# A change to a kernel

A Trainium2 kernel in raw Bass. Each change is traced through the code before it is run; then its result is given, and at the end why.

## The inputs

From the reference program:

~~~python
D_MODEL = 1024
BATCH = 1
SEQ = 512
DEPTH = 2
HEAD_DIM = 64
N_TOK_HEADS = 12
TOK_W = N_TOK_HEADS * HEAD_DIM
N_MEM_HEADS = 4
MEM_W = N_MEM_HEADS * HEAD_DIM
MIX_W = TOK_W + MEM_W
N_MEM = 256
Q_BLOCK = 128
DECAY_LORA = 64
AAA_LORA = 64
GATE_LORA = 128
RWKV_SHIFT_W = 3 * TOK_W + DECAY_LORA + AAA_LORA + GATE_LORA
RWKV_IN_W = RWKV_SHIFT_W + MEM_W
FOX_IN_W = 4 * TOK_W + N_TOK_HEADS + MEM_W
N_EXPERTS = 64
TOP_K = 6
D_EXPERT = 256
D_SHARED = 256
ROUTED_SCALE = 2.5
EXPERT_BLOCK = 128
N_FOX_LAYERS = (DEPTH + 1) // 2
N_RWKV_LAYERS = DEPTH // 2
DEEPNORM_ALPHA = (2 * DEPTH) ** 0.25
DEEPNORM_BETA = (8 * DEPTH) ** -0.25
LN_EPS = 1e-5
GN_EPS = 64e-5
kernel_name = 'hybrid_fox_rwkv7_memxattn_moe_deepnorm'
~~~

The reference program's inputs, by name, type and shape:

~~~text
x: float32 [1, 512, 1024]
mem: float32 [1, 256, 1024]
mem_ln_g: float32 [1024]
mem_ln_b: float32 [1024]
w_mem_kv: float32 [1024, 512]
fox_w_in: float32 [1, 1024, 3340]
fox_b_f: float32 [1, 12]
rwkv_w_in: float32 [1, 1024, 2816]
rwkv_mu: float32 [1, 2560]
rwkv_w0: float32 [1, 768]
rwkv_w2: float32 [1, 64, 768]
rwkv_a0: float32 [1, 768]
rwkv_a2: float32 [1, 64, 768]
rwkv_g2: float32 [1, 128, 768]
rwkv_k_k: float32 [1, 768]
rwkv_k_a: float32 [1, 768]
rwkv_r_k: float32 [1, 12, 64]
rwkv_lnx_g: float32 [1, 768]
rwkv_lnx_b: float32 [1, 768]
w_out: float32 [2, 1024, 1024]
ln1_g: float32 [2, 1024]
ln1_b: float32 [2, 1024]
w_router: float32 [2, 1024, 64]
router_bias: float32 [2, 64]
w_exp_gate: float32 [2, 64, 1024, 256]
w_exp_up: float32 [2, 64, 1024, 256]
w_exp_down: float32 [2, 64, 256, 1024]
w_sh_gate: float32 [2, 1024, 256]
w_sh_up: float32 [2, 1024, 256]
w_sh_down: float32 [2, 256, 1024]
ln2_g: float32 [2, 1024]
ln2_b: float32 [2, 1024]
~~~

## The kernel

This version passes the check below. Parts that the changes do not touch are left out, as marked.

~~~python
from contextlib import ExitStack
import numpy as np
import concourse.bass as bass
from concourse import mybir
F32, BF16, F16, I32, U32 = mybir.dt.float32, mybir.dt.bfloat16, mybir.dt.float16, mybir.dt.int32, mybir.dt.uint32
ALU, ACT, AX = mybir.AluOpType, mybir.ActivationFunctionType, mybir.AxisListType
P = 128
D = 1024
T = 512
NT = T // P
KD = D // P
DEPTH = 2
# ... lines 13 to 22 left out
PAIRS = E // 2
# ... lines 24 to 26 left out
MAX_PASSES = PAIRS + T * TOPK // SLOTS
NOBODY = 4096
PASS_STEPS = 2
WSLOTS = 3
# ... lines 31 to 48 left out
class Chain:
    def __init__(self, eng, sem, start=0):
        self.eng, self.sem, self.n = eng, sem, start
    def inc(self, ins):
        ins.then_inc(self.sem, 1)
        self.n = self.n + 1
        return ins
    def __call__(self, ins):
        self.inc(ins)
        self.eng.wait_ge(self.sem, self.n)
class Phase(ExitStack):
    def __init__(self, nc):
        super().__init__()
        self.nc, self.sems = nc, []
    def sem(self, name):
        self.sems.append(self.nc.alloc_semaphore(name=name))
        return self.sems[-1]
    def __exit__(self, *what):
        if what[0] is None:
# ... lines 68 to 70 left out
def wait_from(eng, sem, value):
    if not (isinstance(value, int) and value <= 0):
        eng.wait_ge(sem, value)
def constants(K, scope):
    nc = K.nc
    def sb(name, shape, dt=F32):
        return scope.enter_context(nc.sbuf_tensor(name, shape, dt))
    K.ident = sb("ident", [P, P])
    K.before = sb("before", [P, P], BF16)
    K.ident16 = sb("ident16", [P, P], BF16)
    K.causal = sb("causal", [P, P], BF16)
    K.upto = sb("upto_f32", [P, P])
    K.ones = sb("ones_f32", [P, P])
    K.heads = sb("heads", [P, P])
    K.masks4 = sb("masks4", [P, 4 * P], BF16)
    K.level = sb("level", [P, 7, P], BF16)
    K.blocks = sb("blocks", [P, P // BW, BW], BF16)
    K.ones16 = sb("ones16", [P, P], BF16)
    K.iota_e = sb("iota_e", [P, E])
    K.iota_s = sb("iota_s", [P, LEVELS, 2, SLOTS], F16)
    K.even = sb("even", [P, MAX_PASSES // 2])
    K.iota_j = sb("iota_j", [P, TOPK])
    K.levels = sb("levels", [P, EXTRA])
    K.rev_e = sb("rev_e", [P, E])
    K.rev_col = sb("rev_col", [P, 1])
    K.rank_at = sb("rank_at", [P, E])
    K.is_sorted = sb("is_sorted", [P, 1])
    K.fixed_rank = sb("fixed_rank", [P, 1])
    K.e_col16 = sb("e_col16", [P, 1], BF16)
    K.slot_cols = sb("slot_cols", [P, NT, PAIRS, 4], BF16)
    K.rank = sb("rank", [P, NT, E])
    K.gates = sb("gates", [P, NT, TOPK])
    K.plan_pair = sb("plan_pair", [1, MAX_PASSES + 4], I32)
    K.plan_level = sb("plan_level", [1, MAX_PASSES + 4], I32)
    K.plan_slot = sb("plan_slot", [1, MAX_PASSES + 4], I32)
    K.plan_turn = sb("plan_turn", [1, MAX_PASSES + 4], I32)
    K.plan_end = sb("plan_end", [1, PAIRS], I32)
    K.plan_turns = sb("plan_turns", [1, 1], I32)
    K.plan_expert = sb("plan_expert", [1, E], I32)
    scratch = sb("iota_scratch", [P, T // 2], I32)
    K.constants_made = scope.enter_context(nc.semaphore("constants_made"))
    ranked = K.rank_at[:, 4:E].rearrange("p (i j k) -> p i j k", i=ROUNDS, k=2)
    def make(pool):
        step = Chain(pool, K.constants_made)
        step.inc(pool.memset(K.ident[:], 0.0))
        step.inc(pool.memset(K.before[:], 1.0))
        step.inc(pool.memset(K.ones16[:], 1.0))
        step.inc(pool.memset(K.ident16[:], 0.0))
        step.inc(pool.memset(K.causal[:], 0.0))
        step.inc(pool.memset(K.upto[:], 1.0))
        step.inc(pool.memset(K.ones[:], 1.0))
        step.inc(pool.memset(K.rank[:], -1.0))
        step(pool.memset(K.slot_cols[:], 0.0))
        step.inc(pool.affine_select(out=K.ident[:], in_=K.ident[:], compare_op=ALU.not_equal, fill=1.0, base=0,
                                    pattern=[[-1, P]], channel_multiplier=1))
        K.ident_made = step.n
        step.inc(pool.affine_select(out=K.ident16[:], in_=K.ident16[:], compare_op=ALU.not_equal, fill=1.0, base=0,
                                    pattern=[[-1, P]], channel_multiplier=1))
        step.inc(pool.affine_select(out=K.causal[:], in_=K.causal[:], compare_op=ALU.is_ge, fill=-1e30, base=0,
                                    pattern=[[-1, P]], channel_multiplier=1))
        step.inc(pool.affine_select(out=K.upto[:], in_=K.upto[:], compare_op=ALU.is_ge, fill=0.0, base=0,
                                    pattern=[[1, P]], channel_multiplier=-1))
        step.inc(pool.affine_select(out=K.before[:], in_=K.before[:], compare_op=ALU.is_ge, fill=0.0, base=-1,
# ... lines 134 to 175 left out
        K.all_made = step.n
    return make
class FirstPass:
    def __init__(self, K, L, scope):
        def sb(name, shape, dt):
            return scope.enter_context(K.nc.sbuf_tensor(f"first_{name}{L}", shape, dt, side="right"))
        def sem(name):
            return scope.enter_context(K.nc.semaphore(f"first_{name}{L}"))
        self.K = K
        self.x = sb("x", [P, D], F32)
        self.onehot = sb("onehot", [P, NT, 2, SLOTS], BF16)
        self.tok_f, self.tok, self.ahead = sb("tok_f", [P, 1], F32), sb("tok", [P, 1], I32), sb("ahead", [P, 3], I32)
        self.cleared, self.onehot_made, self.slots_made, self.tok_made, self.index_made, self.gathered = (
            sem(n) for n in ("cleared", "onehot_made", "slots_made", "tok_made", "index_made", "gathered"))
        self.slots = K.banks[6][:, 0:4]
    def one_hot(self, dve):
        K = self.K
# ... lines 193 to 212 left out
        K = self.K
# ... lines 214 to 220 left out
class SharedExpert:
    def __init__(self, K, L):
        self.room, self.gate_room = ExitStack(), ExitStack()
        scope = self.room
        self.hidden = scope.enter_context(K.nc.sbuf_tensor(f"sh_h{L}", [P, 2, T], F32, side="right"))
        self.src = K.in_["w_sh_down"][L].rearrange("(j p) d -> p j d", p=P)
        self.first = FirstPass(K, L, self.room)
        self.gate = self.gate_room.enter_context(K.nc.sbuf_tensor(f"w_shg{L}", [P, KD * FE], F32, side="right"))
        self.gate_src = K.in_["w_sh_gate"][L].rearrange("(p k) f -> p (k f)", k=KD)
        self.bias = self.gate_room.enter_context(K.nc.sbuf_tensor(f"router_bias{L}", [P, 1, E], F32, side="right"))
        self.bias_src = K.in_["router_bias"][L:L + 1, :].broadcast_to([P, E])
        self.bias_loaded = scope.enter_context(K.nc.semaphore(f"router_bias{L}_loaded"))
        self.loaded = scope.enter_context(K.nc.semaphore(f"w_shd{L}_loaded"))
        self.gate_loaded = scope.enter_context(K.nc.semaphore(f"w_shg{L}_loaded"))
# ... lines 235 to 240 left out
def routed_experts_tables(K, L, shared):
    nc, X, XT, ident = K.nc, K.X, K.XT, K.ident
    B = K.banks
    with Phase(nc) as scope:
        def sb(name, shape, dt=F32):
            return scope.enter_context(nc.sbuf_tensor(f"{name}{L}", shape, dt))
# ... lines 247 to 273 left out
        turn = sb("turn", [P, MAX_PASSES // 2])
# ... lines 275 to 285 left out
        steps = sem("steps")
        with nc.Block() as block:
# ... lines 288 to 354 left out
            def _(dve):
                step = Chain(dve, steps)
# ... lines 357 to 361 left out
                for t in range(NT):
                    step(dve.max(top[:, t, :], choose[:, t, :]))
                    last = dve.max_index(top_at[:, t, :], top[:, t, :], choose[:, t, :])
                    step.inc(last)
                dve.wait_ge(steps, step.n)
# ... lines 367 to 369 left out
                for t in range(NT):
                    step.inc(dve.tensor_tensor(hot4[:, t], top_f[:, t, 0:TOPK].unsqueeze(2).to_broadcast([P, TOPK, E]),
                                               K.iota_e[:].unsqueeze(1).to_broadcast([P, TOPK, E]), ALU.is_equal))
                dve.wait_ge(steps, step.n)
                for t in range(NT):
                    step.inc(dve.tensor_tensor(hotw4[:, t], hot4[:, t], K.iota_j[:].unsqueeze(2).to_broadcast([P, TOPK, E]), ALU.mult))
                dve.wait_ge(steps, step.n)
# ... lines 377 to 380 left out
                step.inc(dve.tensor_copy(placeT[:], B[6][0:E, :]))
                step.inc(dve.scalar_tensor_tensor(key_row[:, FIXED:E], B[7][0:E, E + FIXED:2 * E], float(E), K.rev_e[0:E, FIXED:E], ALU.mult, ALU.add))
# ... lines 383 to 399 left out
                with nc.allow_low_precision(reason="multiples of 512 up to 2560 are exact in bfloat16"):
                    step.inc(dve.tensor_scalar(K.slot_cols[:, :, :, 2:4], at.rearrange("p t (i a) -> p t i a", a=2), float(T), -float(T), ALU.mult, ALU.add))
                dve.wait_ge(ranked, 1)
                for t in range(NT):
                    step.inc(dve.scalar_tensor_tensor(K.rank[:, t, 0:E], B[5][:, t * E:(t + 1) * E], 1.0, mask[:, t, :], ALU.add, ALU.mult))
                dve.wait_ge(steps, step.n)
# ... lines 406 to 414 left out
                step(dve.tensor_scalar(turn[:], K.even[:], end[:, PAIRS - 1:PAIRS], None, ALU.is_lt))
                step(dve.tensor_reduce(gsum[:, 0, :], turn[:], AX.X, ALU.add))
                step.inc(dve.tensor_copy(K.plan_turns[:], gsum[0:1, 0, :]))
                step(dve.scalar_tensor_tensor(gsum[:, 1, :], gsum[:, 0, :], 2.0, end[:, PAIRS - 1:PAIRS], ALU.mult, ALU.subtract))
                step(dve.tensor_scalar(end[:, PAD_PAIR:PAIRS], end[:, PAD_PAIR:PAIRS], gsum[:, 1, :], None, ALU.add))
                step.inc(dve.tensor_copy(K.plan_end[:], end[0:1, :]))
# ... lines 421 to 429 left out
                for t in range(NT):
                    step.inc(dve.tensor_tensor(hotw4[:, t], hot4[:, t], score[:, t, :].unsqueeze(1).to_broadcast([P, TOPK, E]), ALU.mult))
                dve.wait_ge(plan_turned, 1)
                for q, table in enumerate((K.plan_pair, K.plan_slot, K.plan_level, K.plan_turn)):
                    step.inc(dve.tensor_copy(table[:], B[4][0:1, q * P:q * P + MAX_PASSES + 4]))
                dve.wait_ge(steps, step.n)
# ... lines 436 to 444 left out
def load_expert(K, sp, L, e, slot, a, m, third=None):
# ... lines 446 to 449 left out
def expert_loop(K, L, shared, out=None, next_weights=None):
    nc, B, ident = K.nc, K.banks, K.ident
    with Phase(nc) as scope:
        def sb(name, shape, dt=F32):
            return scope.enter_context(nc.sbuf_tensor(f"{name}{L}", shape, dt))
# ... lines 455 to 463 left out
        xg = [first.x[:], xt_room[:, D:2 * D]]
        xt = [xt_room[:, (2 + s) * D:(3 + s) * D].rearrange("p (k t) -> p k t", k=KD) for s in range(2)]
        y = [xt_room[:, 0:D], sb("y1", [P, D])[:]]
# ... lines 467 to 481 left out
        steps = sem("steps")
# ... lines 483 to 489 left out
        def loads(turn, w):
            return turn * 32 + (K.w_base[w] + 32)
        def held(eng, value):
            return value if isinstance(value, int) else eng.to_reg(value)
        def loop(eng, body):
# ... lines 495 to 497 left out
            with eng.Fori(1, turns) as turn:
                for u in range(2):
                    body(turn * 2 + u, u)
# ... lines 501 to 532 left out
        def turn_x(pe, s, n):
            pe.wait_ge(gathered[s], through(n, s))
            xk = xg[s].rearrange("p (q k) -> p k q", k=KD)
            for k in range(KD):
                ins = pe.transpose(B[k // 4][:, (k % 4) * P:(k % 4 + 1) * P], xk[:, k, :], ident[:])
                if k % 4 == 3:
                    ins.then_inc(x_turned, 1)
        def keep_xt(eng, s, n, half):
            eng.wait_ge(x_turned, 2 * n + 1 + half)
            dst = xt_room[:, (2 + s) * D + half * 512:(2 + s) * D + half * 512 + 512]
# ... lines 543 to 546 left out
        def gate_up(pe, s, n, turn, w):
# ... lines 548 to 550 left out
            for m, done in ((0, gate_done), (1, gate_up_done)):
                pe.wait_ge((K.w_gate, K.w_up)[m][w], loads(turn, w))
# ... lines 553 to 575 left out
        def down(pe, n, turn, w):
            pe.wait_ge(K.w_dn[w], loads(turn, w))
# ... lines 578 to 580 left out
            for half in range(2):
                for j in range(2):
                    for a in range(2):
                        at = j * D + half * 512
# ... lines 585 to 603 left out
        with nc.Block() as block:
            @block.sync
            def _(sp):
# ... lines 607 to 631 left out
                with sp.Fori(0, turns) as turn:
                    for u in range(WSLOTS):
                        refill(turn * WSLOTS + u, u)
# ... lines 635 to 661 left out
            def _(pe):
                turn_x(pe, 0, 0)
                slot_rows(pe, 1, 1)
                def one_pass(n, u):
                    early = isinstance(n, int)
                    slot = None if early and n == 0 else entry(pe, K.plan_slot, n, WSLOTS - 1)
                    turn = 0 if early else entry(pe, K.plan_turn, n, PAIRS // WSLOTS)
                    def from_slot(w):
                        gate_up(pe, u, n, turn, w)
# ... lines 671 to 675 left out
                        down(pe, n, turn, w)
# ... lines 677 to 714 left out
            def _(dve):
                step = Chain(dve, steps)
# ... lines 717 to 723 left out
                def one_pass(n, u):
                    step = Chain(dve, steps, start + n * PASS_STEPS)
# ... lines 726 to 738 left out
class Combination:
    def __init__(self, K, L, scope, shared, out, next_weights, room):
        def sem(name):
            return scope.sem(f"combine{L}_{name}")
        self.K, self.shared, self.out, self.next_weights = K, shared, out, next_weights
        self.rows = K.arena.rearrange("p (t j d) -> p t j d", t=NT, j=TOPK)
        self.y = K.y_rows.rearrange("(j t p) d -> t p j d", j=TOPK, p=P)
        self.diagonal = room[:, 0, :].rearrange("p (t j q) -> p t j q", t=NT, j=BY_TENSOR)
        self.down_room = room[:, 3, :]
        self.loaded_v = [sem(f"rows_v{t}") for t in range(NT)]
        self.loaded_t = [sem(f"rows_t{t}") for t in range(NT)]
        self.added, self.diagonals, self.summed, self.scaled, self.y_stored = (
# ... lines 751 to 757 stand in the diff
        if self.next_weights is not None:
            self.next_weights.begin(sp)
    def load(self, sp):
        K, ln = self.K, self.ln
        sp.wait_ge(self.y_stored, 1)
        for t in range(NT):
            sp.dma_start(self.rows[:, t, BY_VECTOR:TOPK], self.y[t][:, BY_VECTOR:TOPK]).then_inc(self.loaded_t[t], 16)
            sp.dma_start(self.rows[:, t, 0:BY_VECTOR], self.y[t][:, 0:BY_VECTOR]).then_inc(self.loaded_v[t], 16)
        if self.out is not None:
            for t in range(NT):
                sp.wait_ge(ln.done, 2 * (t + 1))
                sp.dma_start(self.out[0, t * P:(t + 1) * P, :], K.X[:, t, :]).then_inc(K.out_stored, 16)
            sp.wait_ge(K.out_stored, 16 * NT)
    def products(self, pe):
        B, shared = self.K.banks, self.shared
# ... lines 773 to 784 left out
        for t in range(NT):
# ... lines 786 to 792 left out
            if self.tiles is not None and t:
                self.tiles.turn(pe, self.ln, t - 1)
        if self.tiles is not None:
            self.tiles.turn(pe, self.ln, NT - 1)
    def sums(self, dve):
        K, X, B = self.K, self.K.X, self.K.banks
        step = Chain(dve, self.added)
        for t in range(NT):
            dve.tensor_scalar_mul(X[:, t, :], X[:, t, :], ALPHA).then_inc(self.scaled, 1)
        for t in range(NT):
            dve.wait_ge(self.loaded_v[t], 16)
            dve.wait_ge(self.scaled, t + 1)
            for j in range(BY_VECTOR):
                step(dve.scalar_tensor_tensor(X[:, t, :], self.rows[:, t, j, :], K.gates[:, t, j:j + 1], X[:, t, :],
                                              ALU.mult, ALU.add))
# ... lines 808 to 815 stand in the diff
    def scale(self, act):
        K = self.K
        for t in range(NT):
            for j in range(BY_TENSOR):
                act.activation(self.diagonal[:, t, j, :], K.ident[:], ACT.Copy,
                               scale=K.gates[:, t, BY_VECTOR + j:BY_VECTOR + j + 1]).then_inc(self.diagonals, 1)
        for t in range(NT):
            self.ln.root(act, t)
            if self.tiles is not None and t:
                self.tiles.copy(act, t - 1)
        if self.tiles is not None:
            self.tiles.copy(act, NT - 1)
class LayerNorm:
    def __init__(self, K, scope, name, g, b, room=None):
        nc = K.nc
        self.src = (g, b)
        if room is not None:
            self.g, self.b = room[:, 0:D], room[:, D:2 * D]
        else:
            self.g = scope.enter_context(nc.sbuf_tensor(f"{name}_g", [P, D], F32))
            self.b = scope.enter_context(nc.sbuf_tensor(f"{name}_b", [P, D], F32))
        self.stats = scope.enter_context(nc.sbuf_tensor(f"{name}_stats", [P, 2, 6], F32))
        four = scope.enter_context(nc.sbuf_tensor(f"{name}_mv", [P, 4], F32))
        self.mv, self.eps, self.rstd = four[:, 0:2], four[:, 2:3], four[:, 3:4]
        self.loaded = scope.sem(f"{name}_loaded")
        self.steps = scope.sem(f"{name}_steps")
        self.normal = scope.sem(f"{name}_normal")
        self.rooted = scope.sem(f"{name}_rooted")
        self.done = scope.sem(f"{name}_done")
# ... lines 845 to 856 stand in the diff
        ins = dve.scalar_tensor_tensor(x, x, self.mv[:, 0:1], self.g[:], ALU.subtract, ALU.mult)
        ins.then_inc(self.normal, 1)
        dve.wait_ge(self.rooted, t + 1)
        step(dve.reciprocal(self.rstd, self.rstd))
        dve.wait_ge(self.normal, t + 1)
        dve.scalar_tensor_tensor(x, x, self.rstd, self.b[:], ALU.mult, ALU.add).then_inc(self.done, 2)
    def root(self, act, t):
# ... lines 864 to 880 stand in the diff
    def parts(self, t, half):
        dst = self.K.XT[:, 4 * half:4 * half + 4, t * P:(t + 1) * P]
        return dst, self.banks[2 * t + half][:].rearrange("p (q t) -> p q t", q=4)
    def copy(self, act, t):
        for half in range(2 if t < NT - 1 else 1):
            act.wait_ge(self.turned, 2 * t + half + 1)
            act.activation(*self.parts(t, half), ACT.Copy).then_inc(self.by_act, 1)
    def await_tile(self, eng, t):
        eng.wait_ge(self.by_act, min(2 * t + 2, 2 * NT - 1))
        if t == NT - 1:
            eng.wait_ge(self.by_dve, 1)
    def copy_last(self, dve):
        dve.wait_ge(self.turned, 2 * NT)
        dve.tensor_copy(*self.parts(NT - 1, 1)).then_inc(self.by_dve, 1)
class Turner:
    def __init__(self, K, scope, name, src, dst, n_tiles, n_blocks=KD, n_banks=4):
        self.n_banks = n_banks
        self.K, self.dst, self.n_tiles, self.n_blocks, self.src = K, dst, n_tiles, n_blocks, src
        self.turned = scope.sem(f"{name}_turned")
        self.by_act = scope.sem(f"{name}_by_act")
        self.by_dve = scope.sem(f"{name}_by_dve")
    def turn(self, pe):
        for k in range(self.n_blocks):
            if k >= 4:
                pe.wait_ge(self.by_dve if k % 2 else self.by_act, (k - 4) // 2 + 1)
            for t in range(self.n_tiles):
                last = pe.transpose(self.K.banks[k % self.n_banks][:, t * P:(t + 1) * P], self.src[:, t, k, :], self.K.ident[:])
            last.then_inc(self.turned, 1)
    def turn_by_tiles(self, pe, tile_loaded):
        for t in range(self.n_tiles):
            pe.wait_ge(tile_loaded[t], 16)
            for k in range(self.n_blocks):
                ins = pe.transpose(self.K.banks[k][:, t * P:(t + 1) * P], self.src[:, t, k, :], self.K.ident[:])
                if t == self.n_tiles - 1:
                    ins.then_inc(self.turned, 1)
    def copy_even(self, act):
        for k in range(0, self.n_blocks, 2):
            act.wait_ge(self.turned, k + 1)
            act.activation(self.dst[:, k, :], self.K.banks[k % self.n_banks][:, 0:self.n_tiles * P], ACT.Copy).then_inc(self.by_act, 1)
    def copy_odd(self, dve):
        for k in range(1, self.n_blocks, 2):
            dve.wait_ge(self.turned, k + 1)
            dve.tensor_copy(self.dst[:, k, :], self.K.banks[k % self.n_banks][:, 0:self.n_tiles * P]).then_inc(self.by_dve, 1)
    def await_block(self, eng, k):
        eng.wait_ge(self.by_dve if k % 2 else self.by_act, k // 2 + 1)
    def await_all(self, eng):
        eng.wait_ge(self.by_act, self.n_blocks // 2)
        eng.wait_ge(self.by_dve, self.n_blocks // 2)
WC = 256
def fox_layer(K, L, j, make_constants):
    nc, B, arena = K.nc, K.banks, K.arena
# ... lines 932 to 947 left out
    room = arena[:, at[0] - NT * D:at[0]]
    NM = NMEM // P
    M = room[:, 0:NM * D].rearrange("p (t d) -> p t d", t=NM)
    MT = room[:, NM * D:NM * D + KD * NMEM].rearrange("p (k t) -> p k t", k=KD)
    w_in = K.in_["fox_w_in"][j].rearrange("(p k) n -> p k n", k=KD)
    mem_room = ExitStack()
    K.k_memT = mem_room.enter_context(nc.sbuf_tensor("k_memT", [P, NMH // 2, NMEM], F32, side="right"))
    c_parts = mem_room.enter_context(nc.sbuf_tensor("c_parts", [P, NH // 2, T], BF16, side="right"))
    K.v_mem = mem_room.enter_context(nc.sbuf_tensor("v_mem", [P, NMEM // P, MEMW], F32, side="right"))
    with Phase(nc) as scope:
        def sb(name, shape, dt=F32):
            return scope.enter_context(nc.sbuf_tensor(name, shape, dt))
# ... lines 960 to 965 left out
        fl = room[0:NH, NM * D:NM * D + T]
# ... lines 967 to 970 left out
        turner = Turner(K, scope, "fox_turn", K.X[:].rearrange("p t (q k) -> p t k q", k=KD), K.XT, NT, n_banks=KD)
# ... lines 972 to 977 left out
        ln = LayerNorm(K, scope, "mem_ln", K.in_["mem_ln_g"].rearrange("(a d) -> a d", a=1),
                       K.in_["mem_ln_b"].rearrange("(a d) -> a d", a=1))
        mem_turner = Turner(K, scope, "mem_turn", M.rearrange("p t (q k) -> p t k q", k=KD), MT, NM)
# ... lines 981 to 1000 left out
        with nc.Block() as block:
            @block.sync
            def _(sp):
# ... lines 1004 to 1007 left out
                for n, (kind, c) in enumerate(chunks):
                    if n == 1:
                        sp.dma_start(M, K.in_["mem"][0].rearrange("(t p) d -> p t d", p=P)).then_inc(loaded_mem, 16)
                        ln.load(sp)
# ... lines 1012 to 1038 left out
            def _(pe):
# ... lines 1040 to 1058 left out
                for n, (kind, c) in enumerate(chunks):
# ... lines 1060 to 1067 left out
                    if n == MEM_AT + 1:
                        pe.wait_ge(kept_a, kept_by_act(MEM_AT))
                        pe.wait_ge(kept_d, MEM_AT)
                        pe.wait_ge(ln.done, 2 * NM)
                        pe.wait_ge(c_kept, 1)
                        mem_turner.turn(pe)
# ... lines 1074 to 1077 left out
                    for o in range(2):
                        bank = bank_of(n, o)
                        if kind == "K":
                            for k in range(KD):
                                last = pe.matmul(bank[:, 0:NMEM], w_mem[:, k, o * P:(o + 1) * P], MT[:, k, :],
                                                 start=(k == 0), stop=(k == KD - 1))
                        elif kind == "V":
                            for k in range(KD):
                                last = pe.matmul(bank[:, 0:MEMW], MT[:, k, o * P:(o + 1) * P], w_mem[:, k, MEMW:2 * MEMW],
                                                 start=(k == 0), stop=(k == KD - 1))
                        else:
                            for t in range(2):
                                for k in range(KD):
                                    tt = 2 * o + t
                                    last = pe.matmul(bank[:, t * WC:(t + 1) * WC], K.XT[:, k, tt * P:(tt + 1) * P], wc[n % NB][:, k, :],
                                                     start=(k == 0), stop=(k == KD - 1))
                        last.then_inc(made, 1)
            def keep(eng, n, o, is_act, kept):
                kind, c = chunks[n]
                eng.wait_ge(made, made_by(n) + 1 + o)
                bank = bank_of(n, o)
                if kind == "K":
                    out, src = K.k_memT[:, o, :], bank[:, 0:NMEM]
                elif kind == "V":
                    out, src = K.v_mem[:, o, :], bank[:, 0:MEMW]
                else:
                    out, src = v[:, 2 * o:2 * o + 2, c * WC:(c + 1) * WC], bank[:].rearrange("p (t c) -> p t c", t=2)
# ... lines 1105 to 1111 left out
            def join(dve, step, n):
# ... lines 1113 to 1117 left out
                step.inc(dve.tensor_tensor(c12, c12, m5, ALU.add))
                step.inc(dve.tensor_tensor(c21, c21, m4, ALU.add))
                dve.wait_ge(seeded, seeds + 4)
                step.inc(dve.tensor_tensor(c11, c11, m4, ALU.add))
                step(dve.tensor_tensor(c22, c22, m1, ALU.add))
                step.inc(dve.tensor_tensor(c11, c11, m5, ALU.subtract))
# ... lines 1124 to 1133 left out
            def _(act):
                turner.copy_even(act)
                for t in range(NM):
                    ln.root(act, t)
# ... lines 1138 to 1147 left out
                    if n == 0:
                        act.wait_ge(f_steps, 2)
                        act.activation(cT[:], cT[:], ACT.Exp, scale=-1.0).then_inc(f_act, 1)
                    if n == 1:
                        act.wait_ge(f_steps, 3)
                        act.activation(cT[:], cT[:], ACT.Ln).then_inc(f_act, 1)
            @block.vector
            def _(dve):
                step = Chain(dve, f_steps)
                turner.copy_odd(dve)
                turner.await_all(dve)
                for i, (one, two, op) in enumerate((((0, 1), (1, 1), ALU.subtract), ((1, 0), (0, 0), ALU.subtract), ((0, 0), (1, 1), ALU.add),
                                                    ((0, 0), (0, 1), ALU.add), ((1, 0), (1, 1), ALU.add))):
                    dve.tensor_tensor(sum_x[i], x_part(*one), x_part(*two), op).then_inc(x_summed, 1)
                dve.wait_ge(loaded_mem, 16)
                for t in range(NM):
                    ln.normalize(dve, M[:, t, :], t)
                join_step = Chain(dve, joins)
                for n, (kind, c) in enumerate(chunks):
                    if n in seven:
                        join(dve, join_step, n)
                    else:
                        keep(dve, n, 1, False, kept_d)
                    if n == MEM_AT:
                        mem_turner.copy_odd(dve)
                    if n == 0:
                        dve.wait_ge(f_made, 1)
                        step(dve.tensor_scalar(fl, B[0][0:NH, :], bf[:], None, ALU.add))
                        step(dve.scalar_tensor_tensor(cT[:], fl, -1.0, fl, ALU.mult, ALU.max))
                        dve.wait_ge(f_act, 1)
                        step(dve.tensor_scalar_add(cT[:], cT[:], 1.0))
                        dve.wait_ge(f_act, 2)
# ... lines 1180 to 1213 left out
class BlockSolver:
    def __init__(self, K, sems, name, heads):
        self.K, self.heads, self.name = K, heads, name
        self.rows = (heads.stop - heads.start) * NT * BLOCKS
        self.stored, self.loaded, self.steps, self.right_steps, self.solved = (
            sems.sem(f"solver_{x}{name}") for x in ("stored", "loaded", "steps", "right_steps", "solved"))
        self.parts = 1
    def take_room(self, scope, n_room=None):
        def sb(n, size):
            return scope.enter_context(self.K.nc.sbuf_tensor(f"solver_{n}{self.name}", [P, size], F32, side="right"))
        size = BW * BW
        self.n_room = sb("n", size)[:] if n_room is None else n_room
# ... lines 1226 to 1241 left out
    def solve(self, eng):
        return self.solve_columns(eng, self.steps, self.term, 0, BW)
    def solve_left(self, eng):
        return self.solve_columns(eng, self.steps, self.term, 0, RIGHT_AT)
    def solve_right(self, eng):
        return self.solve_columns(eng, self.right_steps, self.right_term, RIGHT_AT, BW)
    def solve_columns(self, eng, steps, term_room, first, end):
        step = Chain(eng, steps)
# ... lines 1250 to 1264 left out
class Bases:
    def __init__(self, K, R, sems):
        self.K, self.R = K, R
        self.loaded = [sems.sem(f"base_loaded{c}") for c in range(NT)]
        self.turned, self.made = sems.sem("base_turned"), sems.sem("base_made")
# ... lines 1270 to 1274 left out
    def turn(self, dve, c):
        dve.wait_ge(self.loaded[c], 16)
        for g in range(GROUPS):
            last = dve.transpose(self.K.XT[:, GROUPS + g, c * P:(c + 1) * P], self.K.XT[:, g, c * P:(c + 1) * P])
        last.then_inc(self.turned, 1)
# ... lines 1280 to 1289 left out
def attention(K, L, scope, pairs, d, w_out, solvers=None, bases=None, first_chunk=None):
    nc, B = K.nc, K.banks
    def sb(nm, shape, dt=F32):
        return scope.enter_context(nc.sbuf_tensor(f"att{L}_{nm}", shape, dt))
# ... lines 1294 to 1307 left out
    steps = sem("steps")
# ... lines 1309 to 1314 left out
    def sync(sp):
        if solvers is not None:
# ... lines 1317 to 1326 left out
    def gpsimd(pool):
        if bases is not None:
# ... lines 1329 to 1336 left out
    def tensor(pe):
        def scores(n):
# ... lines 1339 to 1344 left out
            if kind == "tok":
                for rows, bank in halves:
                    pe.matmul(bank[:, 0:w], d["qT"][rows, i, t * P:(t + 1) * P], d["kT"][rows, i, 0:w],
                              start=True, stop=False, skip_group_check=True)
                for rows, bank in halves:
                    pe.matmul(bank[:, 0:w], K.ones16[rows, :], d["bias"][rows, i, 0:w], start=False, stop=False, skip_group_check=True)
                for rows, bank in halves:
                    pe.matmul(bank[:, t * P:(t + 1) * P], K.ident16[:], K.causal[:], start=False, stop=True, skip_group_check=True).then_inc(scored, 1)
            else:
                for rows, bank in halves:
                    pe.matmul(bank[:, 0:w], d["qmT"][rows, i, t * P:(t + 1) * P], K.k_memT[rows, i, :], start=True, stop=True).then_inc(scored, 1)
        def turn(n):
            pe.wait_ge(normed, n + 1)
            if n >= 2:
                pe.wait_ge(kept, n - 1)
            for b in range(n_blocks(n)):
                last = pe.transpose(B[4 + n % 2][:, b * P:(b + 1) * P], prob[n % BUFS][:, b * P:(b + 1) * P], K.ident[:])
            last.then_inc(turned, 1)
# ... lines 1363 to 1377 left out
        if bases is not None:
            pe.wait_ge(K.mem_back, 32)
        for n in range(N + AHEAD + 2 + NT):
# ... lines 1381 to 1386 left out
            if AHEAD <= n < N + AHEAD:
                turn(n - AHEAD)
        if first_chunk is not None:
# ... lines 1390 to 1392 left out
    def scalar(act):
        for n in range(N + AHEAD):
# ... lines 1395 to 1401 left out
            if solvers is not None and 1 <= n <= N:
# ... lines 1403 to 1415 left out
        if first_chunk is not None:
            first_chunk.keep(act)
    def vector(dve):
        step = Chain(dve, steps)
# ... lines 1420 to 1427 left out
        pieces = solvers[1].solve_left(dve) if solvers is not None else iter(())
        for n in range(N + 1):
# ... lines 1430 to 1438 left out
            if n >= 1:
# ... lines 1440 to 1442 left out
                if solvers is not None:
# ... lines 1444 to 1458 left out
        if bases is not None:
# ... lines 1460 to 1463 left out
class OutWeights:
    places = ()
    def __init__(self, K, scope, L):
        self.src = K.in_["w_out"][L].rearrange("(k p) n -> p k n", p=P)
        self.tile = scope.enter_context(K.nc.sbuf_tensor(f"w_out{L}", [P, KD, D], F32))
        self.loaded = scope.enter_context(K.nc.semaphore(f"w_out{L}_loaded"))
# ... lines 1470 to 1473 left out
class LateOutWeights:
# ... lines 1475 to 1477 left out
    def __init__(self, K, scope, L, first_six, last_two):
        self.K = K
        self.src = K.in_["w_out"][L].rearrange("(k p) n -> p k n", p=P)
        self.first_six, self.last_two = first_six, last_two
        self.loaded = {k: scope.enter_context(K.nc.semaphore(f"w_out{L}_rows{k}_loaded")) for k in (6, 0, 2, 4)}
    def load_two(self, eng, k):
        room, at = (self.last_two, k - 6) if k >= 6 else (self.first_six, k)
        eng.dma_start(room[:, at:at + 2, :], self.src[:, k:k + 2, :]).then_inc(self.loaded[k], 16)
    def part(self, k, n):
        room, at = (self.last_two, k - 6) if k >= 6 else (self.first_six, k)
        return room[:, at, n * 512:(n + 1) * 512]
    def await_two(self, pe, k):
        pe.wait_ge(self.loaded[k], 16)
    def product(self, pe, t, n, k):
        return pe.matmul(self.K.banks[self.BANKS[2 * t + n]][:], self.K.XT[:, k, t * P:(t + 1) * P], self.part(k, n),
                         start=(k == self.ORDER[0]), stop=(k == self.ORDER[-1]))
def output_projection(K, L, w_out, shared, tiles_ready=0):
    nc, B, X = K.nc, K.banks, K.X
# ... lines 1496 to 1502 stand in the diff
        router_loaded = scope.sem(f"outp{L}_router_loaded")
        made, added = (scope.sem(f"outp{L}_{n}") for n in ("made", "added"))
        with nc.Block() as block:
            @block.sync
            def _(sp):
                ln.load(sp)
                sp.dma_start(router, K.in_["w_router"][L].rearrange("(p k) e -> p k e", k=KD)).then_inc(router_loaded, 16)
                shared.load(sp)
                for slot, a, m in free:
                    load_expert(K, sp, L, 2 * slot + a, slot, a, m)
                if later:
                    sp.wait_ge(made, 2 * (NT - tiles_ready))
                for slot, a, m in later:
                    load_expert(K, sp, L, 2 * slot + a, slot, a, m)
                for t in range(NT):
                    sp.wait_ge(ln.done, 2 * t + 2)
                    sp.dma_start(K.x_rows[t * P:(t + 1) * P, :], X[:, t, :]).then_inc(K.x_stored, 16)
            @block.tensor
            def _(pe):
                def logits(t):
                    tiles.await_tile(pe, t)
                    if t == 0:
                        pe.wait_ge(router_loaded, 16)
                    for k in range(KD):
                        for rows in (slice(0, P // 2), slice(P // 2, P)):
                            pe.matmul(B[2][rows, t * E:(t + 1) * E], K.XT[:, k, t * P + rows.start:t * P + rows.stop], router[:, k, :],
                                      start=(k == 0), stop=(k == KD - 1))
                if tiles_ready:
                    for t in range(tiles_ready, NT):
# ... lines 1532 to 1535 left out
                        if t == 2:
                            tiles.turn(pe, ln, 0)
                    pe.wait_ge(added, 3)
                else:
                    pe.wait_ge(w_out.loaded, 16)
                    for t in range(NT):
                        for n in range(2):
                            i = 2 * t + n
                            if i >= 4:
                                pe.wait_ge(added, i - 3)
                            for k in range(KD):
                                last = pe.matmul(B[4 + i % 4][:], K.XT[:, k, t * P:(t + 1) * P], w_out.part(k, n),
                                                 start=(k == 0), stop=(k == KD - 1))
# ... lines 1549 to 1565 stand in the diff
                for t in range(NT):
                    for n in range(2):
                        i = 2 * t + n
                        if t >= tiles_ready:
                            dve.wait_ge(made, i + 1 - 2 * tiles_ready)
# ... lines 1571 to 1577 stand in the diff
TILES = TOKW // P
N_VEC = 20 + 5 * TILES
WBUFS = 2
IN_ORDER = (9, 0, 3, 6, 1, 4, 7, 2, 5, 8, 10)
MU, W0, A0, KK, KA, RK = 0, 20, 26, 32, 38, 44
GROUPS, GH = 3, 4
def rwkv_layer(K, L, j, finish_last):
    nc, B, arena = K.nc, K.banks, K.arena
    at = [0]
    def carve(parts, shape, start=None):
        n = int(np.prod(shape))
        s = at[0] if start is None else start
        if start is None:
# ... lines 1591 to 1594 left out
    R.bT_kT = carve(P, (6, D), at[0])
# ... lines 1596 to 1599 left out
    R.tiles = carve(P, (2 * TILES, T))
    qmT = carve(P, (NMH, T))[:, 0:NMH // 2]
    R.Tm = carve(P, (NH, HD), rk_at)
    R.Tm_W0 = carve(P, (2, D), rk_at)
# ... lines 1604 to 1612 left out
    with ExitStack() as outer:
        def sbo(name, shape, dt=F32):
            return outer.enter_context(nc.sbuf_tensor(f"rwkv_{name}", shape, dt))
# ... lines 1616 to 1620 left out
        with Phase(nc) as scope:
            def sb(name, shape, dt=F32):
                return scope.enter_context(nc.sbuf_tensor(f"rwkv_{name}", shape, dt))
# ... lines 1624 to 1643 left out
class RwkvWeights:
    def __init__(self, K, scope, R, j):
        flat, at = K.room_flat, [0]
        def carve(parts, n):
            at[0] += n
            return flat[0:parts, at[0] - n:at[0]]
        self.I, self.R, self.j = K.in_, R, j
        self.src = K.in_["rwkv_w_in"][j].rearrange("(p k) n -> p k n", k=KD)
        self.tiles = [carve(P, KD * P).rearrange("p (k n) -> p k n", k=KD) for s in range(WBUFS)]
        R.w2a2, R.lo, self.rows = carve(P, TOKW), carve(P, T), carve(N_VEC, P)
        R.vec, R.one_ka = carve(P, N_VEC), carve(P, TILES)
        self.loaded = [scope.sem(f"rin_loaded{s}") for s in range(WBUFS)]
        self.small = scope.sem("rin_small")
    def load(self, sp, n):
        col = WC * IN_ORDER[n // 2] + P * (n % 2)
        sp.dma_start(self.tiles[n % WBUFS], self.src[:, :, col:col + P]).then_inc(self.loaded[n % WBUFS], 16)
# ... lines 1660 to 1671 left out
def rwkv_inputs(K, R, j, weights, qmT, solvers, sems):
    nc, B = K.nc, K.banks
    with ExitStack() as scope:
        def sb(name, shape, dt=F32):
            return scope.enter_context(nc.sbuf_tensor(f"rin_{name}", shape, dt))
        def sem(name):
            return sems.sem(f"rin_{name}")
        wc, loaded, small = weights.tiles, weights.loaded, weights.small
# ... lines 1680 to 1691 left out
        tiles = [R.tiles[:, s, :] for s in range(12)]
        r, k, v, ew, ea, sq = tiles[0:3], tiles[3:6], tiles[6:8], tiles[8:10], tiles[10:12], R.sq[:, 0, :]
        made, copied, mixed, steps, vec_t, vec_k, zeroed, bent, gated = (
            sem(n) for n in ("made", "copied", "mixed", "steps", "vec_t", "vec_k", "zeroed", "bent", "gated"))
# ... lines 1696 to 1714 left out
        with nc.Block() as block:
# ... lines 1716 to 1822 left out
            def _(act):
# ... lines 1824 to 1855 left out
                def root(i):
                    act.wait_ge(ssd, i + 1)
                    wait_from(act, norm, i)
                    act.activation(nrm[:], side(i)[:], ACT.Sqrt).then_inc(rooted, 1)
# ... lines 1860 to 1863 left out
                for i in range(TILES):
                    b = base(i)
                    for at, what in ((b, sigmoids), (b + 3, exponents), (b + 4, root), (b + 6, keep_v), (b + 8, keep_diagonal)):
# ... lines 1867 to 1879 left out
            def _(dve):
                step = Chain(dve, steps)
# ... lines 1882 to 1893 left out
                def sums(i):
# ... lines 1895 to 1898 left out
                    for c in range(NT):
                        w = ew[s][:, c * P:(c + 1) * P]
                        step.inc(dve.tensor_tensor_scan(Sx[s][:, c, 1:P + 1], w, w, 0.0, ALU.add, ALU.bypass))
                    dve.wait_ge(steps, step.n)
                    middle, end = Sx[s][:, :, P // 2], Sx[s][:, :, P]
                    step.inc(dve.tensor_scalar_mul(mid[s][:, 0, :], middle, C0))
                    step.inc(dve.tensor_scalar_mul(mid[s][:, 1, :], middle, -C0))
# ... lines 1906 to 1945 left out
def rwkv_chunks(K, R, j, bases, solvers, attend, w_out):
    nc, B = K.nc, K.banks
    with Phase(nc) as scope:
        def sb(name, shape, dt=F32):
            return scope.enter_context(nc.sbuf_tensor(f"rck_{name}", shape, dt))
# ... lines 1951 to 1984 left out
        def tile_of(banks, i):
            return B[banks[i // 4]][:, (i % 4) * P:(i % 4 + 1) * P]
        def part_of(banks, o):
            return B[banks[o]][:, 0:(4, 2)[o] * P]
# ... lines 1989 to 2004 left out
        def by_block(bank, h, rows):
            return B[bank][rows, h * BW:(h + 1) * BW]
        def by_half(banks, h, rows):
            return B[banks[h // HALF_H]][rows, (h % HALF_H) * HD:(h % HALF_H + 1) * HD]
        def half_of(banks, o, rows):
            return B[banks[o]][rows, 0:HALF_H * HD].rearrange("p (h k) -> p h k", h=HALF_H)
        def blocks_of(bank, rows):
            return B[bank][rows, 0:NH * BW].rearrange("p (h k) -> p h k", h=NH)
# ... lines 2013 to 2038 left out
        def a_products(pe, n, at):
# ... lines 2040 to 2046 left out
            if A_BEFORE[at] is not None:
# ... lines 2048 to 2089 left out
        def first_masks(dve, bases):
# ... lines 2091 to 2093 left out
            bases.turn(dve, 0)
            for at in range(NH // 4, NH // 2):
                keep_a(dve, 0, at)
            for c in range(1, NT):
                bases.turn(dve, c)
# ... lines 2099 to 2119 left out
        with nc.Block() as block:
# ... lines 2121 to 2166 left out
            def _(pe):
# ... lines 2168 to 2233 left out
                def y(c):
                    pe.wait_ge(u_even, c + 1)
                    pe.wait_ge(u_odd, c + 1)
                    for _, half in parts:
                        tiles = range(half.start, half.stop)
                        for i in tiles:
# ... lines 2240 to 2245 left out
                        for i in tiles if c else ():
# ... lines 2247 to 2355 left out
            def _(act):
# ... lines 2357 to 2378 left out
                def root(c):
                    act.wait_ge(var_made, c + 1)
                    wait_from(act, spread, c)
                    act.activation(rstd[:], B[OUT[0]][0:NH, 0:P], ACT.Sqrt, bias=eps[:]).then_inc(rooted, 1)
# ... lines 2383 to 2385 left out
                for c in range(NT):
# ... lines 2387 to 2399 left out
                    if c:
                        root(c - 1)
# ... lines 2402 to 2408 left out
                root(NT - 1)
# ... lines 2410 to 2493 left out
def shared_state(nc, scope, ins):
    def sb(name, shape, dt=F32):
        return scope.enter_context(nc.sbuf_tensor(name, shape, dt))
    def sem(name):
        return scope.enter_context(nc.semaphore(name))
    K = Names()
    K.nc, K.in_ = nc, ins
    K.banks = [scope.enter_context(nc.psum_tensor(f"bank{i}", [P, 512], F32)) for i in range(8)]
    K.X = sb("X", [P, NT, D])
    K.XT = sb("XT", [P, KD, T])
    K.Xk = K.X[:].rearrange("p t (q k) -> p t k q", k=KD)
    K.W = sb("W", [P, 2, 2, 3, KD * FE])
    K.arena = K.W[:].rearrange("p a b c d -> p (a b c d)")
    K.room = sb("room", [P, 2, KD * FE])
    K.room_flat = K.room[:].rearrange("p a n -> p (a n)")
    K.k_kept = nc.dram_tensor("k_kept", [P, NMH // 2, NMEM], F32).ap()
    K.v_kept = nc.dram_tensor("v_kept", [P, NMEM // P, MEMW], F32).ap()
    K.mem_stored, K.mem_back = sem("mem_stored"), sem("mem_back")
    K.x_rows = nc.dram_tensor("x_rows", [T, D], F32).ap()
    K.y_rows = nc.dram_tensor("y_rows", [TOPK * T, D], F32).ap()
    K.blocks_in = nc.dram_tensor("blocks_in", [NH, NT, BLOCKS, BW, BW], F32).ap()
    K.blocks_out = nc.dram_tensor("blocks_out", [NT, BLOCKS, BW, NH, BW], F32).ap()
    K.solved_stored = sem("solved_stored")
    K.w_gate = [sem(f"w_gate{s}") for s in range(WSLOTS)]
    K.w_up = [sem(f"w_up{s}") for s in range(WSLOTS)]
    K.w_dn = [sem(f"w_dn{s}") for s in range(WSLOTS)]
    K.x_stored, K.out_stored = sem("x_stored"), sem("out_stored")
    return K
def decoder_trunk(nc, ins, out):
    with ExitStack() as scope:
        K = shared_state(nc, scope, ins)
        make_constants = constants(K, scope)
        for L in range(DEPTH):
# ... lines 2527 to 2538 left out
def kernel(**inputs):
# ... lines 2540 to 2549 left out
    out = nc.dram_tensor("out_dram", (1, T, D), F32, kind="ExternalOutput").ap()
# ... lines 2551 to 2553 left out
~~~

## The check

Each version is built for the chip and then run in the instruction-level simulator with its race detector on. The run must end, and the outputs must be finite and agree with the reference within bounds. A version can fail by a data race, a semaphore race, a deadlock, NaN or inf, wrong values, a read of memory that it has not written, or a refusal by the build. The simulator fills memory that was never written with NaN and refuses most reads of bytes that still belong to an earlier tile.

## Change 1, to the kernel above

~~~diff
--- before.py
+++ after.py
@@ -751,7 +751,7 @@
             sem(n) for n in ("added", "diagonals", "summed", "scaled", "y_stored"))
         self.ln = LayerNorm(K, scope, f"ln2_{L}", K.in_["ln2_g"][L:L + 1, :], K.in_["ln2_b"][L:L + 1, :],
                             room[:, 1:3, :].rearrange("p a n -> p (a n)"))
-        self.tiles = TileTurner(K, scope, f"combine_tiles{L}", K.banks) if out is None else None
+        self.tiles = TileTurner(K, scope, f"combine_tiles{L}", K.banks, 2 * NT) if out is None else None
     def load_early(self, sp):
         self.shared.load_down(sp, self.down_room)
         self.ln.load(sp)
@@ -808,8 +808,8 @@
             for half in range(2):
                 dve.wait_ge(self.summed, 2 * t + half + 1)
                 x = X[:, t, half * 512:(half + 1) * 512]
-                step.inc(dve.tensor_tensor(x, x, B[2 * t + half][:], ALU.add))
-            dve.wait_ge(self.added, step.n)
+                step(dve.tensor_tensor(x, x, B[2 * t + half][:], ALU.add))
+                self.ln.half_stats(dve, x, t, half)
             self.ln.normalize(dve, X[:, t, :], t)
         if self.tiles is not None:
             self.tiles.copy_last(dve)
@@ -845,12 +845,15 @@
     def load(self, eng):
         for dst, src in zip((self.g, self.b), self.src):
             eng.dma_start(dst[:], src.broadcast_to([P, D])).then_inc(self.loaded, 16)
+    def half_stats(self, dve, half, t, n):
+        ins = dve.bn_stats(self.stats[:, n, :], half)
+        if n == 1:
+            ins.then_inc(self.steps, 1)
     def normalize(self, dve, x, t):
-        step = Chain(dve, self.steps, t * 3)
+        step = Chain(dve, self.steps, t * 3 + 1)
         if t == 0:
             dve.memset(self.eps, LN_EPS)
-        dve.bn_stats(self.stats[:, 0, :], x[:, 0:512])
-        step(dve.bn_stats(self.stats[:, 1, :], x[:, 512:D]))
+        dve.wait_ge(self.steps, t * 3 + 1)
         step(dve.bn_aggr(self.mv, self.stats[:].rearrange("p a b -> p (a b)")))
         if t == 0:
             dve.wait_ge(self.loaded, 32)
@@ -864,17 +867,17 @@
         act.wait_ge(self.steps, 3 * t + 2)
         act.activation(self.rstd, self.mv[:, 1:2], ACT.Sqrt, bias=self.eps).then_inc(self.rooted, 1)
 class TileTurner:
-    def __init__(self, K, scope, name, banks):
-        self.K, self.banks = K, banks
+    def __init__(self, K, scope, name, banks, n_banks):
+        self.K, self.banks, self.n_banks = K, banks, n_banks
         self.turned = scope.sem(f"{name}_turned")
         self.by_act = scope.sem(f"{name}_by_act")
         self.by_dve = scope.sem(f"{name}_by_dve")
     def turn(self, pe, ln, t):
         pe.wait_ge(ln.done, 2 * t + 2)
-        if t:
-            pe.wait_ge(self.by_act, 2 * t)
         for half in range(2):
-            bank = self.banks[2 * t + half]
+            n = 2 * t + half
+            bank = self.banks[n]
+            wait_from(pe, self.by_act, n + 1 - self.n_banks)
             for q in range(4):
                 last = pe.transpose(bank[:, q * P:(q + 1) * P], self.K.Xk[:, t, 4 * half + q, :], self.K.ident[:])
             last.then_inc(self.turned, 1)
@@ -1496,7 +1499,7 @@
     with Phase(nc) as scope:
         ln = LayerNorm(K, scope, f"ln1_{L}", K.in_["ln1_g"][L:L + 1, :], K.in_["ln1_b"][L:L + 1, :], K.W[:, 1, 1, 2, :])
         router = K.W[:, 1, 1, 1, 0:KD * E].rearrange("p (k e) -> p k e", k=KD)
-        tiles = TileTurner(K, scope, f"outp_tiles{L}", [B[0], B[1]] * NT)
+        tiles = TileTurner(K, scope, f"outp_tiles{L}", [B[0], B[1], B[7 if tiles_ready else 3]] * NT, 3)
         places = [(slot, a, m) for slot in range(2) for m in range(3) for a in range(2) if (slot, a, m) not in LAST_PLACES]
         later = [place for place in places if place in w_out.places]
         free = [place for place in places if place not in later]
@@ -1549,17 +1552,20 @@
                             last.then_inc(made, 1)
                         if t == 2:
                             tiles.turn(pe, ln, 0)
-                logits(0)
-                for t in range(1, NT):
+                for t in range(1, NT - 1):
                     tiles.turn(pe, ln, t)
-                    logits(t)
+                    logits(t - 1)
+                logits(NT - 2)
+                tiles.turn(pe, ln, NT - 1)
+                logits(NT - 1)
             @block.scalar
             def _(act):
-                for t in range(NT):
+                for t in range(NT - 1):
                     ln.root(act, t)
-                    if t == NT - 2:
-                        tiles.copy(act, 0)
-                for t in range(1, NT):
+                tiles.copy(act, 0)
+                tiles.copy(act, 1)
+                ln.root(act, NT - 1)
+                for t in range(2, NT):
                     tiles.copy(act, t)
             @block.vector
             def _(dve):
@@ -1571,7 +1577,8 @@
                         xs = X[:, t, n * 512:(n + 1) * 512]
                         bank = B[w_out.BANKS[i] if tiles_ready else 4 + i % 4]
                         dve.scalar_tensor_tensor(xs, xs, ALPHA, bank[:], ALU.mult, ALU.add).then_inc(added, 1)
-                    dve.wait_ge(added, 2 * t + 2)
+                        dve.wait_ge(added, i + 1)
+                        ln.half_stats(dve, xs, t, n)
                     ln.normalize(dve, X[:, t, :], t)
                 tiles.copy_last(dve)
 C0 = float(np.exp(-0.5))
~~~

### Trace

1. The hunks, in order.
- Combination.__init__: passes `2 * NT` = 8 as a bank count to TileTurner.
- Combination.sums: each half add is now `step(...)`, followed by `self.ln.half_stats(dve, x, t, half)`. It touches X, banks 2t+half, `added`, ln2 stats and ln2 steps.
- LayerNorm: new `half_stats`; `normalize` loses both `bn_stats`, starts its Chain at `t * 3 + 1`, and gains `dve.wait_ge(self.steps, t * 3 + 1)`.
- TileTurner: new `n_banks`; the wait on `by_act` becomes `n + 1 - n_banks` per half.
- output_projection: tile banks [B0, B1, B7 or B3] * 4, count 3.
- output_projection PE and ACT: the order of turn, logits, root and copy changes.
- output_projection DVE: waits on `added` per half, then calls half_stats.

2. The `added` Chain in Combination.sums. Each `step` waits for its own completion, so x is written before half_stats reads it. The row products for tile t also use `step`, so the count runs on without gaps. The old `dve.wait_ge(self.added, step.n)` is covered by the wait inside the second `step`.

3. Counts in LayerNorm.steps for a caller that uses half_stats. Tile 0: the n=1 `bn_stats` gives 1, `bn_aggr` gives 2, the reciprocal gives 3. Tile 1: 4, 5, 6. Tile 3: 10, 11, 12. ACT waits `3 * t + 2`, which is 2, 5 and 11, the bn_aggr values. The Chain starts at 3t+1, so its waits are 3t+2 and 3t+3. These agree.

4. Is the n=0 `bn_stats`, which has no increment, finished when bn_aggr reads it? The n=1 call follows it on the same engine and bn_aggr waits on that one. The Trainium skill calls the VectorE queue strict FIFO and says one intervening DVE op also removes the stale read. The pair had the same form inside the old normalize. In both new callers a waited add now also stands between the two. Stats of tile t+1 overwrite stats of tile t only after that tile's bn_aggr, which was waited on. No fault here.

5. `self.eps` memset at t == 0 is now followed by a wait on steps and then bn_aggr. ACT reads eps after steps reaches 2, which bn_aggr posts; bn_aggr comes behind the memset on the same strict FIFO queue, and the n=1 stats no longer stand between them. ACT's bias operand is therefore ordered through bn_aggr.

6. TileTurner in Combination: n runs 0..7 and `n + 1 - 8` is at most 0, so `wait_from` emits nothing. Bank n is distinct for each n. Its last reader is the DVE add of `B[2 * t + half]`, completed before `ln.done` reaches 2t+2, and turn(t) waits on that. Later products go to other banks, those of tiles above t.

7. TileTurner in output_projection: the bank of n is n % 3 in the list. n=3 reuses B0 and waits by_act 1, the copy of n=0. n=4 waits 2, n=5 waits 3, n=6 waits 4, n=7 waits 5 (copy of n=4). ACT posts by_act in order of n, so each value names the right copy. `parts` takes `self.banks[2 * t + half]`, the same list. copy_last reads index 7, B1.

8. Is there a cycle between PE and ACT in output_projection? PE turn(1): n=2 waits for nothing, n=3 waits for copy(0), which follows root(2). root(2) needs DVE's tile 2. In the else branch all `made` matmuls precede; in the tiles_ready branch t=3's `made` does not gate tile 2. turn(3): n=6 needs by_act 4 from copy(1), before root(3); n=7 needs 5 from copy(2), after root(3), which needs only DVE. Of PE and ACT, DVE needs `made` and root, and in `copy_last`, after its last tile, the last `turned`. No cycle.

9. Banks: without tiles_ready the projection writes `B[4 + i % 4]`, banks 4 to 7, and logits write B[2], so B3 does not meet them. With tiles_ready B7 is taken; LateOutWeights.BANKS and lines 1532 to 1535 are left out, so whether its last DVE read is covered by `pe.wait_ge(added, 3)` or ln.done cannot be read from the print. This stays open as a minor risk.

10. output_projection DVE: i = 2t+n, `added` is incremented once per i by DVE alone, and the wait for i+1 precedes half_stats. Both halves are thus covered, and the removed `2 * t + 2` wait equals the last of these.

11. Who else calls `normalize`? fox_layer builds a third LayerNorm: `ln = LayerNorm(K, scope, "mem_ln", ...)`. Its DVE body prints, with no gap:
`dve.wait_ge(loaded_mem, 16)`
`for t in range(NM):`
`ln.normalize(dve, M[:, t, :], t)`.
No hunk touches these lines, and no `half_stats` call stands there.

12. Running that for t=0: `mem_ln_steps` is fresh at 0. normalize issues the eps memset, without an increment, then `dve.wait_ge(self.steps, 1)`. Increments of this semaphore come from half_stats at n == 1 and from the Chain steps behind this very wait (bn_aggr, reciprocal). ACT's root only waits on it: `act.wait_ge(self.steps, 3 * t + 2)`, and increments `rooted`. ln.load increments `loaded`. So the value stays 0 and DVE never passes.

13. Could a left-out line supply the increment? half_stats is a name born in this diff, and every added line is printed; the only two calls are in Combination.sums and output_projection, on their own LayerNorm objects. So no old line calls it.

14. Consequences: ACT stops in `ln.root(act, 0)` at steps >= 2, since `turner.copy_even(act)` comes before it. PE, at chunk MEM_AT + 1 at the latest, stops on `pe.wait_ge(kept_a, kept_by_act(MEM_AT))`, which stands ahead of `pe.wait_ge(ln.done, 2 * NM)` = 4. The DVE keeps for the chunks never run, so the block cannot end. With DEPTH = 2, N_FOX_LAYERS = 1, so the fox layer does run; no runtime value avoids it.

15. Could a different failure come before? mem_ln statistics never get computed, but bn_aggr never starts either, so no unwritten stats are read. fox_layer's turner and sums before this wait are unchanged. The changed operands are the same kinds as before (fp32 X halves of 512 columns, stats [P, 6]), and no tile grows, so the build has nothing new to refuse.

16. Weighing: the mem_ln wait has no producer on any schedule, and it stands in the fox layer's first block, where the changed turner order and B7 play no part. The open B7 question is only possible and lies in an output projection with tiles_ready. The forecast is a hang: DVE waiting for `mem_ln_steps` >= 1, with ACT and PE behind it.

Verdict before the run: it deadlocks (chance of passing: 2 in 100).

### Result

The version deadlocked.

~~~text
DeadlockException: Deadlock detected!
simulate(): machine quiescent with 23 timeline(s) still parked — deadlock:
  core 0 I-1004: parked on SemWait { wait: SyncWait { sync_type: semaphore, id: 136, ant_name: Some("mem_ln_steps"), wait_mode: sem_ge_imm, wait_value: Some(2), wait_reg: None }, receive_overhead_ns: 8 }
  core 0 I-1143: parked on SemWait { wait: SyncWait { sync_type: semaphore, id: 136, ant_name: Some("mem_ln_steps"), wait_mode: sem_ge_imm, wait_value: Some(1), wait_reg: None }, receive_overhead_ns: 7 }
[cut]
~~~

## Trying a fix

Step 12 found this fault: `mem_ln_steps` >= 1 at I-1143 is DVE's new wait in `normalize`; >= 2 at I-1004 is ACT's `root(0)` from step 14. The cut message hides the other 21 timelines. `fox_layer`, the printed caller left behind, must issue both `half_stats` per tile.

~~~diff
--- before.py
+++ after.py
@@ -1165,4 +1165,6 @@
                 dve.wait_ge(loaded_mem, 16)
                 for t in range(NM):
+                    for half in range(2):
+                        ln.half_stats(dve, M[:, t, half * 512:(half + 1) * 512], t, half)
                     ln.normalize(dve, M[:, t, :], t)
                 join_step = Chain(dve, joins)
~~~

For `mem_ln` tile 0 the counts become 1, 2, 3 and for tile 1 they become 4, 5, 6, as `normalize` and `root` expect. Both halves are read after `loaded_mem` reaches 16, and tile 1 overwrites the statistics only after a waited `bn_aggr`. No space is added. The remaining risk is a second fault hidden by the hang, chiefly the new use of bank 7 in the output projection with `tiles_ready`, whose bank order is not printed. Chance of passing: 87 in 100.

The patched version passed the check.

The pass confirms that `mem_ln` lacked only its `half_stats` calls, and no second fault showed behind the hang in the simulator; the patched version was not run on a chip. The patch cures the fault and gives up no part of the change. The two statistics could also be issued inside `normalize` for callers that do not use the helper. The forecast's worry about bank 7 rested on left-out lines.

## Why change 1 failed

A wait needs increments that can reach its count without the wait having passed first; on the engine that waits, they must stand before the wait. The rule comes from the code and the message. The passing kernel issued both `bn_stats` inside `normalize`, with the increment on the second, which served every caller. A chip would be expected to hang too, since the Trainium skill's "Debugging Trainium Hangs" lists an unsatisfiable set of semaphore waits as a usual cause (not run).

The trace in hindsight. The forecast of the trace was right. Step 12 decided it, and step 11 found the third caller.

Step 6 rested partly on left-out lines for "Later products go to other banks". Step 9 marked its B7 question as open, because the `BANKS` values and part of the projection loop are not printed. The patched version keeps the same B7 choice and passed, so no fault showed in the simulator; that settles nothing about the chip. Its pass also agrees with step 8's finding of no cycle in `output_projection`.

To carry over. When work and its semaphore increment move out of a shared method into a new helper, list every caller of the method, also those outside the diff, and check that each one still gets the increment: from the helper ahead of the wait on the same engine, or from another engine that does not depend on this wait.
